# A change to a kernel

A Trainium2 kernel in Tile. Each change is traced through the code before it is run; then its result is given, and at the end why.

## The inputs

From the reference program:

~~~python
D_MODEL = 1024
BATCH = 1
SEQ = 256
DEPTH = 1
CTX_LEN = 256
GRID_W = 64
N_HEADS = 8
HEAD_DIM = 64
D_ATTN = N_HEADS * 2 * HEAD_DIM
D_HYENA = D_MODEL
SHORT_CONV = 3
FILTER_EMB = 33
FILTER_ORDER = 64
DECAY_TARGET = 1e-2
FAST_DECAY_PCT = 0.3
SLOW_DECAY_PCT = 1.5
D_FF = 2816
ROPE_THETA = 10000.0
Q_BLOCK = 128
N_MOD = 9
N_PROJ = 3 * D_HYENA + 3 * D_ATTN + 2 * D_MODEL
SPLITS = (3 * D_HYENA, 3 * D_HYENA + D_ATTN, 3 * D_HYENA + 2 * D_ATTN, 3 * D_HYENA + 3 * D_ATTN)
EPS = 1e-6
RWKV_HEAD = 64
RWKV_HEADS = 8
RWKV_DIM = RWKV_HEADS * RWKV_HEAD
W_LORA = 64
A_LORA = 64
G_LORA = 128
DECAY_SCALE = math.exp(-0.5)
LNX_EPS = 64e-5
ATT_HEADS = 8
ATT_KV_HEADS = 2
ATT_HEAD = 64
ATT_DIM = ATT_HEADS * ATT_HEAD
KV_DIM = ATT_KV_HEADS * ATT_HEAD
WINDOW = 128
BLOCK = 128
NEG_INF = -1e30
N_EXPERTS = 16
CAPACITY_FACTOR = 2
EXPERT_FF = 1024
NORM_EPS = 1e-6
RWKV_COLS = 3 * RWKV_DIM + G_LORA + 2 * W_LORA + 2 * A_LORA
_drawn_inputs = setup_inputs
def setup_inputs(seed=0):
    out = dict(first_inputs(seed))
    for name, value in second_inputs(seed + 1).items():
        if name != "x":
            out[name + "_2"] = value
    return out
def setup_inputs(seed=0):
    import zlib
    import numpy as np
    out = dict(_drawn_inputs(seed))
    spreads = {}
    factors = {'norm_g': 3.218,
     'hy_conv_b': 47.46,
     'filt_b1': 5.152,
     'filt_b2': 4.894,
     'filt_b3': 3.166,
     'filt_freq': 8.0,
     'lambda_q1': 5.025,
     'lambda_k1': 7.134,
     'subln_g': 92.349,
     'w_up_f_2': 3.54,
     'w_up_b_2': 3.886,
     'k_k_2': 200.0,
     'ln_x_b_2': 7.825,
     'attn_sink_2': 14.864,
     'a_up_f_2': 2.703,
     'a_up_b_2': 2.935,
     'k_a_2': 3.783,
     'ln_x_w_2': 2.955}
    for name, (base, spread) in spreads.items():
        noise = np.random.default_rng([zlib.crc32(name.encode()), seed]).standard_normal(out[name].shape)
        drawn = base * np.exp(spread * noise) if base else spread * noise
        out[name] = jnp.asarray(drawn.astype(out[name].dtype))
    for name, factor in factors.items():
        out[name] = (out[name] * factor).astype(out[name].dtype)
    return out
~~~

## The kernel

This version passes the check below. Parts that the changes do not touch are left out, as marked.

~~~python
import itertools
import math
from contextlib import ExitStack
import numpy as np
import concourse.bass as bass
import concourse.tile as tile
from concourse import mybir
F32 = mybir.dt.float32
F32R = mybir.dt.float32r
BF16 = mybir.dt.bfloat16
U32 = mybir.dt.uint32
I32 = mybir.dt.int32
# ... lines 13 to 17 left out
D = 1024
KT = 8
FF = 2816
FF_PARTS = (4, 4, 4, 4, 2, 4)
EPS = 1e-6
TWO_PI_HI = 6.28125
TWO_PI_LO = 2.0 * math.pi - 6.28125
ROUND = 12582912.0
DECAY = math.exp(-0.5)
# ... lines 27 to 35 stand in the diff
    ("c", 8), ("c_ctx", 8), ("b_ada", 72), ("norm_g", 48), ("hy_conv_w", 72), ("hy_conv_b", 24),
    ("hy_bias", 8), ("subln_g", 1), ("norm_mix_g_2", 8), ("mu_prev_2", 15), ("mu_next_2", 15),
    ("a0_f_2", 4), ("a0_b_2", 4), ("k_k_2", 4), ("k_a_2", 4), ("r_k_2", 4), ("ln_x_w_2", 4), ("ln_x_b_2", 4),
    ("norm_ffn_g_2", 8),
]
_PVO = {}
_n = 0
for _name, _w in _PV:
# ... lines 44 to 46 left out
class Net:
    def __init__(self, tc, A, out, tap=None):
# ... lines 49 to 52 left out
        self.psum_pool("ps1", mm=3, at=3, aux=2)
# ... lines 54 to 60 left out
        self.junk = self.cst.tile([128, 1], F32, name="junk")
        self.eps = self.cst.tile([128, 1], F32, name="eps")
        nc.vector.memset(self.eps, EPS)
    def pool(self, name, bufs, space=None, side=None, es=None):
# ... lines 65 to 75 left out
        self.ps = self.pool(name, 1, space=PSUM, es=self.psx)
    def pt(self, tag, shape):
        return self.ps.tile(shape, F32, name=tag, tag=tag, bufs=self.banks[tag])
# ... lines 79 to 81 left out
    def mm(self, shape):
        return self.pt("mm", shape)
    def at(self, shape):
        return self.pt("at", shape)
    def aux(self, shape):
        return self.pt("aux" if "aux" in self.banks else "a0", shape)
# ... lines 88 to 93 left out
    def weights(self, src, ring=False):
        nc = self.nc
        kt, cols = src.shape[1:]
        raw = self.raw_tile() if ring else self.wp.tile([128, kt, cols], F32, name="raw", tag="raw", bufs=self.n_raw)
        nc.sync.dma_start(out=raw, in_=src)
# ... lines 99 to 101 left out
        for k in range(0, kt, n):
            self.split(raw[:, k:k + n], hi[:, k:k + n], lo[:, k:k + n])
# ... lines 104 to 107 left out
    def mm3(self, ps, w, x, first, last):
# ... lines 109 to 111 left out
        nc.tensor.matmul(out=ps, lhsT=w[1], rhs=x[0], start=False, stop=last)
    def gemm(self, *args, **kw):
        for _ in self.gemm_steps(*args, **kw):
            pass
    def gemm_steps(self, src, x, n, consume, c0=0, c1=None, steps=1, ring=False):
        i = 0
        for c in range(c0, src.shape[0] if c1 is None else c1):
            hi, lo = self.weights(src[c], ring)
            kt, w = src.shape[2:]
            for m in range(w // 128):
                ps = self.mm([128, n])
                s = slice(m * 128, m * 128 + 128)
                for k in range(kt):
                    self.mm3(ps, (hi[:, k, s], lo[:, k, s]), (x[0][:, k, :], x[1][:, k, :]), k == 0, k == kt - 1)
                    if k < kt - 1 and (k + 1) % (kt // steps) == 0:
# ... lines 127 to 130 left out
    @staticmethod
    def run(steps):
        for _ in steps:
            pass
    @staticmethod
    def weave(main, side, per=1):
        for _ in main:
            for _ in range(per):
                next(side, None)
    def square_sum(self, x, out, table=False):
        nc = self.nc
        junk = self.wk.tile([128, 512], BF16, name="sqj", tag="sqj", bufs=1)
        nc.scalar.activation(out=junk[:, 0:x.shape[-1]], in_=x, func=AF.Square, accum_out=out)
        if table:
            nc.scalar.activation(out=self.junk, in_=junk[:, 0:1], func=AF.Sqrt)
    def rstd(self, parts):
        nc = self.nc
        r = self.wk.tile([128, 1], F32, name="rstd", tag="rstd", bufs=6)
        if parts.shape[-1] > 1:
            nc.vector.tensor_reduce(out=r, in_=parts, axis=AX.X, op=ALU.add)
            parts = r
        nc.scalar.activation(out=r, in_=parts, func=AF.Sqrt, scale=1.0 / D, bias=self.eps)
        nc.vector.reciprocal(out=r, in_=r)
        return r
    def stats(self, n=1):
        return [self.wk.tile([128, 4], F32, name="stat", tag="stat", bufs=8) for _ in range(n)]
    def diagonal(self, col, pool=None):
        d = (pool or self.wk).tile([128, 128], F32, name="diag", tag="diag", bufs=4 if pool else DIAG)
        self.nc.vector.tensor_scalar(out=d, in0=self.ident, scalar1=col, scalar2=None, op0=ALU.mult)
        return d
    def row(self, a, pool, tag):
        nc = self.nc
        out = []
        for n in range(2):
            out.append(pool.tile([128, 512], F32, name="row", tag=tag, bufs=2))
            ps = self.aux([128, 512])
# ... lines 167 to 172 left out
        for tt, d in enumerate(diag):
            self.nc.tensor.matmul(out=ps[:, tt * 128:tt * 128 + 128], lhsT=s[tt][:, k * 128:k * 128 + 128], rhs=d, start=True, stop=True)
    def ada_start(self):
        nc = self.nc
        self.sc = self.wk.tile([128, 8, 2], F32, name="sc")
        for v, nm in enumerate(("c", "c_ctx")):
            nc.scalar.activation(out=self.sc[:, :, v], in_=self.p(nm, 0, 8), func=AF.Silu)
        self.mods = self.wk.tile([128, 72, 2], F32, name="mods")
        self.nlam = self.wk.tile([128, 1], F32, name="nlam")
    def ada_raw(self, chunk, q, half, pool, bufs):
        raw = pool.tile([128, 4, 256], F32, name="araw", tag="araw", bufs=bufs)
        self.nc.sync.dma_start(out=raw, in_=self.A["w_ada"][chunk * 4 + q, :, half * 4:half * 4 + 4, :])
        return raw
    def ada_pe(self, chunk, q, pool):
        nc = self.nc
        ps = self.at([2, 256])
        for half in range(2):
            raw = self.ada_raw(chunk, q, half, pool, 10)
            for k in range(4):
                nc.tensor.matmul(out=ps, lhsT=self.sc[:, half * 4 + k, :], rhs=raw[:, k, :], start=(half + k == 0),
                                 stop=(half * 4 + k == 7))
        row = pool.tile([2, 256], F32, name="arow", tag="arow", bufs=2)
        nc.vector.tensor_copy(out=row, in_=ps)
        pc = self.mm([128, 2, 2])
        for m in range(2):
            nc.tensor.matmul(out=pc[:, m, :], lhsT=row[:, m * 128:m * 128 + 128], rhs=self.ident[0:2, 0:2], start=True, stop=True)
# ... lines 199 to 205 stand in the diff
            for v, acc in enumerate(accs):
                ps = self.aux([128, 2])
                for m in range(2):
                    nc.tensor.matmul(out=ps[:, m:m + 1], lhsT=acc[:, m * 128:m * 128 + 128], rhs=self.ones[:, 0:1],
                                     start=True, stop=True)
                o = chunk * 8 + q * 2
                nc.vector.tensor_tensor(out=self.mods[:, o:o + 2, v], in0=ps, in1=self.p("b_ada", o, 2), op=ALU.add)
# ... lines 213 to 219 stand in the diff
                        if half + k == 0:
                            nc.vector.tensor_scalar(out=acc, in0=raw[:, k, :], scalar1=c, scalar2=None, op0=ALU.mult)
                        else:
                            nc.vector.scalar_tensor_tensor(out=acc, in0=raw[:, k, :], scalar=c, in1=acc, op0=ALU.mult, op1=ALU.add)
                if half and late:
                    finish(*late.pop())
                yield
            late.append((chunk, q, accs))
        finish(*late.pop())
        yield
    def pre_coef(self, v, g, scale):
        a = self.wk.tile([128, 8], F32, name="coef", tag="coef", bufs=2)
        self.nc.vector.scalar_tensor_tensor(out=a, in0=self.mods[:, scale * 8:scale * 8 + 8, v], scalar=1.0,
                                            in1=self.p("norm_g", g * 8, 8), op0=ALU.add, op1=ALU.mult)
        return a
    def post_row(self, pool, tag, v, g, gate, factor):
        a = self.wk.tile([128, 8], F32, name="coef", tag="coef", bufs=2)
        self.nc.vector.scalar_tensor_tensor(out=a, in0=self.mods[:, gate * 8:gate * 8 + 8, v], scalar=factor,
                                            in1=self.p("norm_g", g * 8, 8), op0=ALU.mult, op1=ALU.mult)
        return self.row(a, pool, tag)
    def postnorm(self, s, y, sums, squares):
        nc = self.nc
        for tt in range(2):
            r = self.rstd(sums[tt])
            for n in range(2):
                c = slice(n * 512, n * 512 + 512)
                nc.vector.scalar_tensor_tensor(out=s[tt][:, c], in0=y[:, tt, c], scalar=r, in1=s[tt][:, c], op0=ALU.mult, op1=ALU.add)
                if squares:
                    self.square_sum(s[tt][:, c], squares[tt][:, n:n + 1])
                yield
    def prenorm(self, s, v, g, shift, scale, squares, h):
        nc = self.nc
        a = self.pre_coef(v, g, scale)
        diag = [self.diagonal(self.rstd(squares[tt][:, 0:2])) for tt in range(2)]
        yield
        for k in range(KT):
            ps = self.at([128, T])
            self.turned(ps, s, k, diag)
            t = self.wk.tile([128, T], F32, name="nt", tag="nt", bufs=3)
# ... lines 259 to 265 left out
    def ffn_hidden(self, l, h, y, n, pl, side=iter(())):
# ... lines 267 to 269 left out
        for part, nt in enumerate(FF_PARTS):
            hid = [pl.tile([128, nt, n], F32R, name=f"hid{i}", tag=f"hid{i}") for i in "hl"]
            for j in range(0, nt, 2):
# ... lines 273 to 275 left out
                for i, w in enumerate((wg, wu)):
                    for m in range(2):
                        ps = self.pt(("mm", "at")[i], [128, n])
# ... lines 279 to 284 left out
                        else:
                            nc.vector.tensor_tensor(out=a[m], in0=a[m], in1=ps, op=ALU.mult)
                            self.split(a[m], hid[0][:, j + m, :], hid[1][:, j + m, :])
                        next(side, None)
            done += nt
            if part == len(FF_PARTS) - 1:
                return hid
            for c in range(2):
                w = self.weights(self.A[f"w_ff_out{l}{part}"][c])
                for tt in range(n // 128):
                    ps = self.out_tile(hid, w, tt)
                    o = y[:, tt, c * 512:c * 512 + 512]
                    if part == 0:
                        nc.scalar.copy(out=o, in_=ps)
                    else:
                        nc.vector.tensor_tensor(out=o, in0=o, in1=ps, op=ALU.add)
                    next(side, None)
    def out_tile(self, hid, w, tt):
        ps = self.mm([128, 512])
        n = hid[0].shape[1]
        t = slice(tt * 128, tt * 128 + 128)
        for k in range(n):
            self.mm3(ps, (hid[0][:, k, t], hid[1][:, k, t]), (w[0][:, k, :], w[1][:, k, :]), k == 0, k == n - 1)
        return ps
    def ffn_last(self, w, hid, y, t0, row, sums):
        nc = self.nc
        for c in range(2):
            for tt in range(2):
                ps = self.out_tile(hid, w[c], t0 + tt)
                o = y[:, t0 + tt, c * 512:c * 512 + 512]
                nc.vector.tensor_tensor(out=o, in0=o, in1=ps, op=ALU.add)
                self.square_sum(o, sums[tt][:, c:c + 1], c + tt == 0)
                nc.vector.tensor_tensor(out=o, in0=o, in1=row[c], op=ALU.mult)
                yield
    def first_ffn(self):
        nc = self.nc
        self.wk_es = ExitStack()
        self.wk = self.pool("wk", 1, side="left", es=self.wk_es)
        self.sx = self.cst.tile([128, 2, D], F32, name="sx")
        self.xs = [self.sx[:, tt, :] for tt in range(2)]
        self.weight_pool(3, 2)
        self.filt_es = ExitStack()
        pf = self.pool("filt", 1, side="left", es=self.filt_es)
        self.h_es = ExitStack()
        hp = self.pool("h", 1, side="right", es=self.h_es)
        pair = lambda: [hp.tile([128, KT, 2 * T], F32R, name=f"h{q}", tag=f"h{q}") for q in "hl"]
        self.pair = pair
        cut = [slice(0, T), slice(T, 2 * T)]
        part = lambda x, i: [q[:, :, cut[i]] for q in x]
        self.u = pf.tile([128, KT, T], F32, name="u")
        self.x1 = [pf.tile([128, T], F32, name=f"x1{m}") for m in range(2)]
        es = ExitStack()
        pl = self.pool("ffn0", 1, es=es, side="right")
        yt = pl.tile([128, 4, D], F32, name="y")
        y = yt.rearrange("p a d -> p (a d)").rearrange("p (k t) -> p k t", k=KT)
# ... lines 340 to 345 stand in the diff
            for i, q in enumerate((1, 0)):
                self.ada_pe(q, 0, tmp)
                nc.sync.dma_start(out=(self.sx, ctx)[i], in_=self.A["xc"][i])
            for i in range(2):
                sums = self.stats(2)
                for tt in range(2):
                    for n in range(2):
                        self.square_sum(x[2 * i + tt][:, n * 512:n * 512 + 512], sums[tt][:, n:n + 1], n + tt == 0)
                diag += [self.diagonal(self.rstd(st[:, 0:2]), tmp) for st in sums]
            h = pair()
            for q in range(4):
                for k in (2 * q, 2 * q + 1):
                    ps = self.mm([128, 2 * T])
                    self.turned(ps, x, k, diag)
                    if k % 2:
# ... lines 361 to 369 stand in the diff
                                               op0=ALU.add, op1=ALU.mult)
                for j in range(2):
                    k = 2 * q + j
                    for i in range(2):
                        t = self.wk.tile([128, T], F32, name="nt", tag="nt", bufs=3)
                        nc.scalar.activation(out=t, in_=y[:, k, cut[i]], func=AF.Identity, scale=a[:, j, i:i + 1],
                                             bias=self.mods[:, k, i:i + 1])
                        self.split(t, h[0][:, k, cut[i]], h[1][:, k, cut[i]])
        pl = self.pool("ffn0h", 1, es=es, side="right")
        items = [(ch, q, 2 if ch < 5 else 1) for ch in range(2, 9) for q in range(4)]
        h3 = pf.tile([64, T], F32, name="h3")
        side = itertools.chain(self.ada_steps(items, pl), self.filter_mlp(pl, h3), self.filters(pl, pf, h3))
        hid = self.ffn_hidden(0, h, yt, 2 * T, pl, side)
        for _ in side:
            pass
        ctx = []
        for tt in range(2):
            ctx.append(pl.tile([128, D], F32, name="ctx", tag="araw", bufs=2))
            nc.sync.dma_start(out=ctx[tt], in_=self.A["xc"][1, :, tt])
        def norms(i, sums):
            s = (self.xs, ctx)[i]
            sq = self.stats(2)
            yield from self.postnorm(s, yt[:, 2 * i:2 * i + 2, :], sums, sq)
            yield from self.prenorm(s, i, 2, 3, 4, sq, part(self.h, i))
        w = [self.weights(self.A[f"w_ff_out0{len(FF_PARTS) - 1}"][c]) for c in range(2)]
        sums = self.stats(4)
        self.run(self.ffn_last(w, hid, yt, 0, self.post_row(pl, "act", 0, 1, 2, 0.5), [x[:, 0:2] for x in sums[0:2]]))
        self.h = pair()
        row = self.post_row(pl, "act", 1, 1, 2, 0.5)
        self.weave(norms(0, [x[:, 0:2] for x in sums[0:2]]), self.ffn_last(w, hid, yt, 2, row, [x[:, 0:2] for x in sums[2:4]]))
        side = norms(1, [x[:, 0:2] for x in sums[2:4]])
        for g in range(2):
            self.weave(self.mixer_z(g), side, 4)
        for _ in side:
            pass
        es.close()
    def filters(self, pl, pf, h3):
        dft = [self.dft_table(pl, i) for i in range(2)]
        self.tcol = pl.tile([128, 2], F32, name="tcol")
        self.nc.scalar.dma_start(out=self.tcol, in_=self.A["tcol"])
        self.hy = [([pf.tile([128, 2, 512], F32, name=f"K{i}{n}") for i in "rs"], pf.tile([128, 4], F32, name=f"rn{n}"))
                   for n in range(2)]
        yield
        for n in range(4):
            yield from self.hyena_filter(pl, h3, n, dft)
    def dft_table(self, pl, i, eng=None):
        raw = pl.tile([128, 2, T], F32, name="dftr", tag="dec", bufs=1)
        self.nc.scalar.dma_start(out=raw, in_=self.A["dft"][:, i])
        t = [pl.tile([128, 2, T], F32R, name=f"dft{i}{q}") for q in "hl"]
        self.split(raw, t[0], t[1], eng)
        return t
    def filter_mlp(self, pl, h3):
        nc = self.nc
        tmp = lambda nm: pl.tile([128, 256], F32, name=nm, tag=nm, bufs=1)
        f = pl.tile([128, 2, 256], F32, name="w4", tag="w4").rearrange("p a b -> p (a b)")[0:64, 0:208]
        nc.scalar.dma_start(out=f, in_=self.A["fpk"])
        z = tmp("habs0")[0:33]
        nc.scalar.dma_start(out=z, in_=self.A["zT"])
        a, n = tmp("habs1")[0:64], tmp("delta")[0:64]
        h = z
        for i in range(3):
            ps = self.aux([64, T])
# ... lines 432 to 440 left out
            h = tmp("dec")[0:64] if i < 2 else h3
            nc.scalar.activation(out=h, in_=a, func=AF.Sin)
            yield
        pr = tmp("delta")[0:64, 0:2]
# ... lines 445 to 447 left out
        ps = self.aux([128, 2])
        nc.tensor.matmul(out=ps, lhsT=self.ones[0:64, :], rhs=pr, start=True, stop=True)
        e = tmp("habs1")[:, 0:2]
# ... lines 451 to 454 left out
    def hyena_filter(self, pl, h3, n, dft):
# ... lines 456 to 458 left out
        part = lambda nm: [pl.tile([128, 2, 256], F32R, name=f"{nm}{i}", tag=f"{nm}{i}") for i in "hl"]
        tmp = lambda nm: pl.tile([128, 256], F32, name=nm, tag=nm, bufs=1)
        hp, hm = part("ya"), part("yb")
        dl = tmp("delta")
# ... lines 463 to 465 left out
        ab = []
        for mt in range(2):
            dec = tmp("dec")
            nc.scalar.activation(out=dec, in_=dl, func=AF.Exp, scale=self.tcol[:, mt:mt + 1])
            ps = self.aux([128, 2, 256])
# ... lines 471 to 475 left out
            a, b = tmp(f"habs{mt}"), tmp("hsum")
# ... lines 477 to 479 left out
            ab.append(a)
            for dst, op in ((hp, ALU.add), (hm, ALU.subtract)):
                b = tmp("hsum")
# ... lines 483 to 487 left out
        psn = self.aux([128, 2])
        for j in range(2):
            for mt in range(2):
                nc.tensor.matmul(out=psn[:, j:j + 1], lhsT=ab[mt][:, j * 128:j * 128 + 128], rhs=self.ones[:, 0:1],
# ... lines 492 to 494 left out
        for ft in range(2):
            ps = self.aux([128, 2, 256])
# ... lines 497 to 505 left out
    def hyena_conv(self, pl, n, dft, u, ypre):
# ... lines 507 to 509 left out
        part = lambda nm: [pl.tile([128, 2, 512], F32R, name=f"{nm}{i}", tag=f"{nm}{i}") for i in "hl"]
        ut = part("ut")
        for tt in range(2):
# ... lines 513 to 561 left out
    def mixer_z(self, g):
# ... lines 563 to 569 left out
        yield from self.gemm_steps(self.A["w_in"], hx, T, keep, 4 + g, 5 + g)
        yield from self.gemm_steps(self.A["w_in"], hx, T, mul, 8 + g, 9 + g)
    def mixer(self):
# ... lines 573 to 576 left out
        with ExitStack() as es:
            pl = self.pool("mix", 1, es=es, side="right")
            yh = [pl.tile([128, KT, T], F32R, name=f"yh{i}", tag=f"yh{i}") for i in "hl"]
            with ExitStack() as es2:
# ... lines 581 to 587 left out
                for g in range(2, 4):
                    self.weave(self.mixer_z(g), convs[0], 2)
                side = itertools.chain(*convs)
                self.weave(self.gemm_steps(w, hx, T, lambda m, ps: self.short_conv(ps, m, x0[:, m, :]), 0, 4), side, 2)
                for _ in side:
# ... lines 593 to 600 left out
            o = [p2.tile([128, KT, T], F32R, name=f"o{i}") for i in "hl"]
# ... lines 602 to 606 left out
            values = lambda: [pa.tile([128, 4, 256], F32R, name=f"v{q}", tag=f"v{q}", bufs=2) for q in "hl"]
            def kvq(g, kk, qq, v):
                hi, lo = self.weights(w[16 + g])
                for m in range(2):
# ... lines 611 to 616 left out
                    t = [pa.tile([128, 2 * T], F32R, name=f"k{q}", tag=f"k{q}", bufs=3) for q in "hl"]
# ... lines 618 to 621 left out
                def q_done(m, ps):
                    t = [pa.tile([128, T], F32R, name=f"q{q}", tag=f"q{q}", bufs=3) for q in "hl"]
                    self.rope(pa, ps, rope[:, 0:2, :], t[0], t[1])
                    qq.append(t)
                yield from self.gemm_steps(w, hx, T, q_done, 12 + g, 13 + g)
# ... lines 627 to 636 left out
            for g in range(4):
                kk, qq, v = [], [], []
                self.weave(kvq(g, kk, qq, v), side)
                for _ in side:
# ... lines 641 to 643 left out
            for _ in range(2):
                for q in "hl":
# ... lines 646 to 649 left out
            self.weave(self.gemm_steps(w, hx, T, gates_done, 24, 32), side, 1)
            for _ in side:
# ... lines 652 to 656 left out
            def da_done(m, ps):
                t = self.wk.tile([128, T], F32, name="da", tag="nt", bufs=3)
# ... lines 659 to 664 left out
            row = self.post_row(pl, "row", 0, 3, 5, 1.0)
            sums = self.stats(2)
            for c in range(4):
                hi, lo = self.weights(self.A["w_o"][c])
                o = slice(c * 256, c * 256 + 256)
                for tt in range(2):
                    ps = self.mm([128, 256])
                    t = slice(tt * 128, tt * 128 + 128)
                    for k in range(KT):
                        self.mm3(ps, (mix[0][:, k, t], mix[1][:, k, t]), (hi[:, k, :], lo[:, k, :]), k == 0, k == KT - 1)
                    self.square_sum(ps, sums[tt][:, c:c + 1], c + tt == 0)
                    nc.vector.tensor_tensor(out=y[:, tt, o], in0=ps, in1=row[c // 2][:, c % 2 * 256:c % 2 * 256 + 256], op=ALU.mult)
            self.squares = self.stats(2)
            self.run(self.postnorm(self.xs, y, sums, self.squares))
        self.h_es.close()
    def second_ffn(self):
        self.weight_pool(4, 3)
        with ExitStack() as es:
            pl = self.pool("ffn1", 1, es=es, side="right")
            h = [pl.tile([128, KT, T], F32R, name=f"h{q}") for q in "hl"]
            self.run(self.prenorm(self.xs, 0, 4, 6, 7, self.squares, h))
            y = pl.tile([128, 2, D], F32, name="y")
            hid = self.ffn_hidden(1, h, y, T, pl)
            w = [self.weights(self.A[f"w_ff_out1{len(FF_PARTS) - 1}"][c]) for c in range(2)]
            sums = [x[:, 0:2] for x in self.stats(2)]
            self.run(self.ffn_last(w, hid, y, 0, self.post_row(pl, "row", 0, 5, 8, 0.5), sums))
            self.squares = self.stats(2)
            self.run(self.postnorm(self.xs, y, sums, self.squares))
    def attend(self, pa, qq, kk, v, g, o):
        nc = self.nc
        raw_o = pa.tile([128, 2, T], F32, name="rawo", tag="rawo", bufs=1)
        psq = self.aux([128, 2, T])
        for m in range(2):
            q, k = qq[m], kk[m]
            pT = [pa.tile([128, 4, T], F32R, name=f"pT{i}", tag=f"pT{i}", bufs=2) for i in "hl"]
            for qt in range(2):
                st = pa.tile([128, 4], F32, name="st", tag="st", bufs=4)
                p = []
                for mp in range(2):
# ... lines 704 to 725 left out
            sq = self.wk.tile([128, T], F32, name="sq", tag="nt", bufs=3)
            nc.scalar.activation(out=sq, in_=raw_o[:, m, :], func=AF.Square)
            nc.tensor.matmul(out=psq[:, m, :], lhsT=self.ones, rhs=sq, start=True, stop=True)
# ... lines 729 to 734 left out
    def plain_norm(self, s, squares, g, h):
        nc = self.nc
        diag = [self.diagonal(self.rstd(squares[tt][:, 0:2])) for tt in range(2)]
        for k in range(KT):
            ps = self.pt(("a0", "a1")[k % 2], [128, T])
# ... lines 740 to 743 left out
    def block2(self):
        nc = self.nc
        A = self.A
        self.psum_pool("ps2", mm=2, a0=2, a1=2, a2=1, a3=1)
# ... lines 748 to 750 left out
        h = [ph.tile([128, KT, T], F32R, name=f"h2{q}") for q in "hl"]
        gates = ph.tile([128, 16, T], F32, name="gates")
        self.weight_pool(2, 2)
        with ExitStack() as es2:
# ... lines 755 to 759 left out
            with ExitStack() as es3:
# ... lines 761 to 765 left out
                self.plain_norm(self.xs, self.squares, self.p("norm_mix_g_2", 0, 8), h)
# ... lines 767 to 778 left out
                self.weave(self.gemm_steps(A["w2_rkv"], h, T, shift(4), 4, 8), side, 2)
                side = itertools.chain(side, self.rwkv_keys(ur))
                self.weave(self.gemm_steps(A["w2_rkv"], h, T, shift(8), 8, 12), side, 2)
                side = itertools.chain(side, self.rwkv_values(ur))
                self.weave(self.gemm_steps(A["w2_rkv"], h, T, shift(0), 0, 4), side, 2)
                for _ in side:
# ... lines 785 to 803 left out
        self.raw = self.pool("moe_raw", 1, side="right", es=self.raw_es)
# ... lines 805 to 814 left out
        with ExitStack() as es2:
            pr = self.pool("proj", 1, es=es2, side="right")
            mg = [pr.tile([128, KT, T], F32R, name=f"mg{q}") for q in "hl"]
# ... lines 818 to 829 left out
            self.logits = lg = [self.pt(f"a{tt}", [128, 16]) for tt in range(2)]
            def logits(c, tt):
                ps = self.pt(f"a{2 + tt}", [128, 2, 128])
# ... lines 833 to 837 left out
                sq = pr.tile([128, T], F32, name="sq2", tag="sq2", bufs=2)
                nc.scalar.activation(out=sq, in_=x, func=AF.Square, accum_out=self.ss[:, tt, c:c + 1])
                if c + tt == 0:
                    nc.scalar.activation(out=self.junk, in_=sq[:, 0:1], func=AF.Sqrt)
# ... lines 842 to 879 left out
    def rwkv_rates(self, pr, ul):
# ... lines 881 to 889 left out
        for d in range(2):
            r = slice(64 * d, 64 * d + 64)
            for tt in range(2):
                ps = self.pt("a1", [128, 512])
# ... lines 894 to 897 left out
        for p in range(4):
            for d in range(2):
                r = slice(64 * d, 64 * d + 64)
                ps = self.pt("a1", [128, T])
# ... lines 902 to 905 left out
    def rwkv_keys(self, ur):
        nc = self.nc
        kk = self.kkn
        for p in range(4):
            nc.vector.tensor_scalar(out=kk[:, p, :], in0=ur[:, 4 + p, :], scalar1=self.p("k_k_2", p), scalar2=None, op0=ALU.mult)
            sq = self.wk.tile([128, T], F32, name="sq", tag="nt", bufs=3)
            nc.scalar.activation(out=sq, in_=kk[:, p, :], func=AF.Square)
            ps = self.pt("a0", [128, T])
            nc.tensor.matmul(out=ps, lhsT=self.rc[:, 4, :], rhs=sq, start=True, stop=True)
            t = self.wk.tile([128, T], F32, name="nt", tag="nt", bufs=3)
# ... lines 916 to 920 left out
    def rwkv_values(self, ur):
        nc = self.nc
        for p in range(4):
            ps = self.pt("a2", [128, 4, 64])
# ... lines 925 to 930 left out
    def lanes(self, pl, ur, q, kv, fill):
        nc = self.nc
        slots = []
        for i in range(4):
            L = {"i": i}
# ... lines 936 to 938 left out
            for nm in ("ab", "ak", "hb", "hk", "bt", "kt"):
                L[nm] = pl.tile([128, 4, 64], F32, name=f"{nm}{i}")
            for nm, shape in (("W", [128, 2, T]), ("kr", [128, 2, T]), ("Wv", [128, T]), ("t0", [128, T]), ("t1", [128, T]),
# ... lines 942 to 947 left out
        def step():
            nonlocal done
            for _ in fill:
                done += 1
                break
        def attend(L, j):
# ... lines 954 to 957 left out
            yield from self.banded(L, j, q, kv)
# ... lines 959 to 965 left out
        while jobs or any(active):
            for i in range(4):
                if active[i] is None and jobs and n >= 4 * i:
                    active[i] = jobs.pop(0)(slots[i])
                if active[i] is not None:
                    try:
                        next(active[i])
# ... lines 973 to 981 left out
    def lane(self, L, p, d, ur):
        nc = self.nc
        r64 = self.r64
        PS = lambda shape: self.pt(f"a{L['i']}", shape)
        c4 = lambda x: x.rearrange("p (c t) -> p c t", c=4)
        W, kr, Wv, t0, t1 = (L[x] for x in ("W", "kr", "Wv", "t0", "t1"))
        kb, rb = c4(kr[:, 0, :]), c4(kr[:, 1, :])
        bb, kh, ab, ak, hb, hk, bt, kt = (L[x] for x in ("bb", "kh", "ab", "ak", "hb", "hk", "bt", "kt"))
        wl, wm, f = L["sm"][:, 0:4], L["sm"][:, 4:8], L["sm"][:, 8:12]
        last = 63 if d == 0 else 0
        ps = PS([128, 2, T])
        for tt in range(2):
# ... lines 994 to 998 left out
        nc.scalar.activation(out=wm, in_=ps[:, 1, 63 - last::64], func=AF.Exp, scale=DECAY)
        nc.vector.tensor_copy(out=wl, in_=W[:, 0, last::64])
# ... lines 1001 to 1007 left out
        nc.vector.tensor_tensor(out=t0, in0=a, in1=kk, op=ALU.mult)
        yield
        nc.vector.tensor_tensor(out=t0, in0=t0, in1=Wv, op=ALU.mult)
# ... lines 1011 to 1013 left out
        for dst, src in ((bb, t0), (kh, t1)):
# ... lines 1015 to 1017 left out
        for src, strict, incl in ((bb, ab, hb), (kh, ak, hk)):
# ... lines 1019 to 1021 left out
            for q, dst in ((0, strict), (1, incl)):
                m = r64[:, 2 * d + q, :].unsqueeze(1).broadcast_to([128, 4, 64])
                nc.vector.tensor_tensor(out=dst, in0=ps[:, :, q, :], in1=m, op=ALU.mult)
                if dst is ab:
                    nc.vector.tensor_tensor(out=ab, in0=ab, in1=r64[:, 4, :].unsqueeze(1).broadcast_to([128, 4, 64]), op=ALU.add)
# ... lines 1027 to 1036 left out
        ps = PS([128, 2, 4, 64])
# ... lines 1038 to 1045 left out
        yield from self.inverse(L, d)
        TT = c4(W[:, 1, :])
        Z, U = c4(Wv), c4(t0)
# ... lines 1049 to 1068 left out
        ps = PS([128, 4, 64])
# ... lines 1070 to 1079 left out
    def mm_heads(self, ps, w, x, start=True, stop=True):
        for r in HEADS:
            self.nc.tensor.matmul(out=ps[r], lhsT=w[r], rhs=x[r], start=start, stop=stop)
    def inverse(self, L, d):
        nc = self.nc
        PS = lambda: self.pt(f"a{L['i']}", [128, 4, 64])
        c4 = lambda x: x.rearrange("p (c t) -> p c t", c=4)
        mask = lambda i: self.r64[:, i, :].unsqueeze(1).broadcast_to([128, 4, 64])
        ab, N, NT, P = L["ab"], c4(L["W"][:, 0, :]), c4(L["W"][:, 1, :]), c4(L["Wv"])
# ... lines 1089 to 1095 left out
        nc.vector.tensor_tensor(out=P, in0=ab, in1=mask(5), op=ALU.mult)
        nc.vector.tensor_reduce(out=cp, in_=P.rearrange("p u (b t) -> p u t b", b=8), axis=AX.X, op=ALU.add)
        X = L["t0"].rearrange("p (u s t) -> p u s t", u=4, s=8)
        nc.vector.tensor_tensor(out=X, in0=cp.unsqueeze(2).broadcast_to([128, 4, 8, 8]),
                                in1=self.d8.unsqueeze(1).unsqueeze(3).broadcast_to([128, 4, 8, 8]), op=ALU.mult)
        ps = self.pt(f"a{L['i']}", [128, 4, 8, 8])
# ... lines 1102 to 1116 left out
        ps = self.pt(f"a{L['i']}", [64, 4, 128])
# ... lines 1118 to 1122 left out
        for level in range(3):
            nc.vector.tensor_tensor(out=P, in0=products(ab, N), in1=mask(6 + level), op=ALU.mult)
# ... lines 1125 to 1129 left out
    def rwkv_out(self, L, p, ur):
        nc = self.nc
        rc = self.rc
        PS = lambda shape: self.pt(f"a{L['i']}", shape)
# ... lines 1134 to 1139 left out
        sq = L["t0"].rearrange("p (c t) -> p c t", c=4)
        nc.scalar.activation(out=sq, in_=y, func=AF.Square)
        nc.vector.tensor_reduce(out=var, in_=sq, axis=AX.X, op=ALU.add)
# ... lines 1143 to 1146 left out
        ps = PS([128, T])
# ... lines 1148 to 1151 left out
        t, b = L["t0"], L["t1"]
# ... lines 1153 to 1159 left out
        ps = PS([128, T])
# ... lines 1161 to 1163 left out
        ps = PS([128, T])
# ... lines 1165 to 1174 left out
    def banded_values(self, pl, kv, L):
        nc = self.nc
        ps = self.pt(f"a{L['i']}", [128, 2, 128])
        for tt in range(2):
            nc.tensor.transpose(out=ps[:, tt, :], in_=kv[:, 1, tt * 128:tt * 128 + 128], identity=self.ident)
        nc.scalar.copy(out=self.v2, in_=ps)
    def banded(self, L, j, q, kv):
        nc = self.nc
        PS = lambda shape: self.pt(f"a{L['i']}", shape)
# ... lines 1184 to 1214 left out
    def moe(self):
        nc = self.nc
        A = self.A
        es = ExitStack()
        pm = self.pool("moe", 1, es=es, side="right")
        x4 = self.x4
        E, CAP = 16, 32
        col = pm.tile([128, 2, 8], F32, name="col")
        self.sp = self.pool("moe_split", 1, es=es, side="left")
        self.raw2 = self.pool("moe_raw2", 1, es=es, side="left")
# ... lines 1225 to 1232 stand in the diff
            nc.scalar.activation(out=self.junk, in_=ss[:, 1, 0:1], func=AF.Exp, scale=-1.0)
            nc.vector.reciprocal(out=ss[:, 0, :], in_=ss[:, 1, :])
            ss = ss[:, 0, :]
            st = pr.tile([128, 2, 2], F32, name="rst")
            for tt in range(2):
                nc.vector.tensor_reduce(out=st[:, 0, tt:tt + 1], in_=self.logits[tt], axis=AX.X, op=ALU.max, negate=True)
            nc.vector.tensor_tensor(out=st[:, 0, :], in0=st[:, 0, :], in1=ss, op=ALU.mult)
            aff = pr.tile([128, 2, E], F32, name="aff")
# ... lines 1241 to 1244 left out
            last = nc.vector.tensor_tensor(out=aff, in0=aff, in1=st[:, 1, :].unsqueeze(2).broadcast_to([128, 2, E]), op=ALU.mult)
            self.busy(WARM[4])
# ... lines 1247 to 1258 left out
            for tt in range(2):
                hf = pr.tile([128, D], F32, name="hf", tag=("P2", "hf")[tt])
                for p in range(4):
                    if p % 2 == 0:
                        s = slice(p * 256, p * 256 + 512)
                        with self.tc.issue_after(last.ins) if tt else ExitStack():
                            nc.vector.tensor_scalar(out=hf[:, s], in0=x4[:, tt, s], scalar1=ss[:, tt:tt + 1], scalar2=None, op0=ALU.mult)
                    self.split(hf[:, p * 256:p * 256 + 256], h[p][:, 0, tt], h[p][:, 1, tt], nc.gpsimd)
            P = pr.tile([128, 2, 4, E, 8], F32R, name="P2", tag="P2")
            rows = {}
            def gather(p, rds):
                if p not in rows:
                    rows[p] = [self.pt(tag, [128, 4, E, 8]) for tag in (("mm", "mm"), ("a0", "a0"), ("a1", "a1"), ("a2", "a3"))[p]]
# ... lines 1272 to 1276 left out
                                stop=(q + tt == 2)))
            for rd in range(4):
                s = slice(rd * 8, rd * 8 + 8)
                nc.vector.max(out=val[:, s], in_=at)
                nc.vector.max_index(out=iu[:, s], in_max=val[:, s], in_values=at)
                if rd < 3:
                    nc.vector.match_replace(out=at, in_to_replace=val[:, s], in_values=at, imm_value=-1.0)
                nc.vector.tensor_copy(out=top[:, 0, s], in_=iu[:, s])
# ... lines 1285 to 1293 stand in the diff
                    for tt in range(2):
                        nc.scalar.activation(out=d[:, tt], in_=ps, func=AF.Abs, bias=self.iota[:, T + 2 + tt:T + 3 + tt])
                    nc.scalar.activation(out=P[:, :, rd], in_=d, func=AF.Relu, scale=-1.0, bias=self.ones[:, 0:1])
                else:
                    for tt in range(2):
                        nc.vector.tensor_scalar(out=P[:, tt, rd], in0=ps, scalar1=self.iota[:, T + tt:T + tt + 1], scalar2=None,
                                                op0=ALU.is_equal)
            for p in (1, 2):
# ... lines 1302 to 1309 left out
            ps = self.pt("a2", [64, 16])
            nc.tensor.transpose(out=ps, in_=top.rearrange("p a s -> p (a s)"), identity=self.ident[0:16, 0:16])
            nc.vector.tensor_copy(out=tc, in_=ps)
            ps = self.pt("a3", [128, 2, 16])
# ... lines 1314 to 1318 left out
        self.psum_pool("psm", eps=3, pt=1, acc00=1, acc01=1, acc10=1, acc11=1)
        pe = self.pool("experts", 1, es=es, side="left")
        acc = [[self.pt(f"acc{tt}{n}", [128, 512]) for n in range(2)] for tt in range(2)]
        gus = {}
        yss = {}
        def gate_up(e):
# ... lines 1325 to 1329 left out
            for m, nm in enumerate(("exp_w_gate_2", "exp_w_up_2")):
                yield from self.expert_mm(A[nm], e, lambda k: xe[:, k], gu[HEADS[m]])
        def hidden(e):
            gu = gus.pop(e)
            pt = self.pt("pt", [128, KT, 2, CAP])
            for f in range(KT):
                nc.tensor.matmul(out=pt[:, f], lhsT=gu[:, f * 128:f * 128 + 128], rhs=self.stack[:, 0:2 * CAP], start=True, stop=True)
            a = pe.tile([128, KT, CAP], F32, name="ea", tag="ea")
            nc.scalar.activation(out=a, in_=pt[:, :, 0, :], func=AF.Silu)
            if e == E - 1:
                nc.scalar.activation(out=self.junk, in_=self.ones[:, 0:1], func=AF.Sqrt, bias=a[:, 0, 0:1])
            nc.vector.tensor_tensor(out=a, in0=a, in1=pt[:, :, 1, :], op=ALU.mult)
            hid = pe.tile([128, KT, 2, CAP], F32R, name="ehid", tag="ehid", bufs=BUFS)
            self.split(a, hid[:, :, 0, :], hid[:, :, 1, :])
            return hid
# ... lines 1345 to 1360 left out
        def begin(s, *tags):
            sums[s.start] = [self.pt(tag, [128, 256]) for tag in tags]
            for tt in range(2):
                nc.tensor.matmul(out=sums[s.start][tt], lhsT=self.ident, rhs=x4[:, tt, s], start=True, stop=False)
        def finish(q, s):
            for tt in range(2):
                ps = sums[s.start][tt]
                nc.tensor.matmul(out=ps, lhsT=sc[:, tt * 128:tt * 128 + 128], rhs=yss[7][:, s], start=False, stop=True)
                nc.scalar.activation(out=sq[:, 0:s.stop - s.start], in_=ps, func=AF.Square, accum_out=self.ss[:, tt, q:q + 1])
                nc.vector.tensor_tensor(out=x4[:, tt, s], in0=ps, in1=gfin[:, s], op=ALU.mult)
        self.run(gate_up(0))
        for e in range(E):
            if e + 1 < E:
                ahead = gate_up(e + 1)
                next(ahead)
# ... lines 1376 to 1382 left out
            hid = hidden(e)
            self.run(ahead)
            down = self.expert_mm(A["exp_w_down_2"], e, lambda k: hid[:, k], yss[e // 2][HEADS[e % 2]], e == E - 1)
            if e + 1 < E:
                self.run(down)
        sc = slots(7)
        gfin, sq = [self.raw_tile().rearrange("p k c -> p (k c)") for _ in range(2)]
        nc.gpsimd.dma_start(out=gfin, in_=A["gfin"][0:1].partition_broadcast(128))
        sums = {0: [acc[0][0], acc[1][0]]}
        parts = slice(0, 512), slice(512, 768), slice(768, 1024)
        begin(parts[1], "pt", "eps")
        begin(parts[2], "acc01", "acc11")
        for n, _ in enumerate(down):
# ... lines 1396 to 1403 left out
        nc.scalar.activation(out=r, in_=r, func=AF.Sqrt, scale=1.0 / D, bias=self.eps)
        nc.vector.reciprocal(out=r, in_=r)
        for s in (slice(0, 512), slice(512, 1024)):
            x = x4[:, 0, s]
            nc.vector.tensor_scalar(out=x, in0=x, scalar1=r[:, 0:1], scalar2=None, op0=ALU.mult)
            nc.sync.dma_start(out=self.out[0, 0:128, s], in_=x)
            x = x4[:, 1, s]
            nc.scalar.activation(out=x, in_=x, func=AF.Copy, scale=r[:, 1:2])
# ... lines 1412 to 1419 stand in the diff
        n = next(self.count) - RAW - 12
        pool, bufs = (self.raw, RAW) if n < 0 or n % (RAW + RAW2) >= RAW2 else (self.raw2, RAW2)
        return pool.tile([128, 4, 256], F32, name="raw", tag="raw", bufs=bufs)
    def expert_mm(self, src, e, x, out, last=False):
        nc = self.nc
        for n in range(4):
            ps = self.pt("eps", [64, 256])
            k0 = 0
            for kt in LAST if last and n == 3 else (4, 4):
                raw = self.raw_tile()[:, 0:kt, :]
                nc.sync.dma_start(out=raw, in_=src[4 * e + n][:, k0:k0 + kt, :])
                hi = self.sp.tile([128, 4, 256], F32R, name="whi", tag="whi", bufs=NSPLIT)
                lo = self.sp.tile([128, 4, 256], F32R, name="wlo", tag="wlo", bufs=NLOW)
                self.split(raw, hi[:, 0:kt], lo[:, 0:kt])
# ... lines 1434 to 1453 left out
def layout(inputs):
    I = {k: np.asarray(v) for k, v in inputs.items()}
# ... lines 1456 to 1541 left out
def kernel(**inputs):
    import concourse.bacc as bacc
    from concourse.bass_utils import run_bass_kernel_spmd
    nc = bacc.Bacc("TRN2", target_bir_lowering=False, num_devices=1)
    arrays = {k: np.ascontiguousarray(v) for k, v in layout(inputs).items()}
    aps = {k: nc.dram_tensor(k, v.shape, mybir.dt.from_np(v.dtype), kind="ExternalInput").ap() for k, v in arrays.items()}
# ... lines 1548 to 1552 left out
~~~

## The check

Each version is built for the chip and then run in the instruction-level simulator with its race detector on. The run must end, and the outputs must be finite and agree with the reference within bounds. A version can fail by a data race, a semaphore race, a deadlock, NaN or inf, wrong values, a read of memory that it has not written, or a refusal by the build. The simulator fills memory that was never written with NaN and refuses most reads of bytes that still belong to an earlier tile. Tile gives a tile its slot at its first write; tiles of one tag take their slots in the order in which the code first writes them, while other ready work may be reordered; a deadlock over slots is found when the kernel is built. The race detector takes semaphore waits and drains, with what follows from them, as order. Queue order serves between TensorE's matmuls and transposes, except in the row-tile case below; on another engine it does not order a compute instruction's write after an earlier compute instruction's read, whatever the distance. It also counts as data races, when nothing orders them, two engines on one PSUM bank and 32-partition quadrant, reads included; two matmuls from different row tiles of one tiling mode into one bank and quadrant; and two Pool instructions in which different Q7 cores both read or both write the same 16 partitions, the cores being counted from each operand's start partition. A wait on an engine's compute instruction covers its earlier compute instructions. Most reads of SBUF or PSUM bytes last written under another tensor's name are refused, padding included.

## Change 1, to the kernel above

~~~diff
--- before.py
+++ after.py
@@ -27,9 +27,12 @@
 RAW, RAW2, NSPLIT, NLOW = 27, 8, 3, 3
 BUFS = 1
 DIAG = 2
+START = 9
+ADAN = 1, 1, 1, 0
+ADA = ((1, 3), (0, 3))
 CUT = 512
 LAST = 4, 2, 2
-WARM = 7, 2, 2, 0, 4
+WARM = 4, 4, 0, 8, 4
 FILL, FILL_RATE = 4, 0.3
 HEADS = (slice(0, 64), slice(64, 128))
 _PV = [
@@ -199,7 +202,7 @@
         o = chunk * 8 + q * 2
         nc.vector.tensor_tensor(out=self.mods[:, o:o + 2, :], in0=pc,
                                 in1=self.p("b_ada", o, 2).unsqueeze(2).broadcast_to([128, 2, 2]), op=ALU.add)
-    def ada_steps(self, items, pool):
+    def ada_steps(self, items, pool, bufs=2):
         nc = self.nc
         late = []
         def finish(chunk, q, accs):
@@ -213,7 +216,7 @@
         for chunk, q, nv in items:
             accs = [pool.tile([128, 256], F32, name="acc", tag="acc", bufs=4) for _ in range(nv)]
             for half in range(2):
-                raw = self.ada_raw(chunk, q, half, pool, 2)
+                raw = self.ada_raw(chunk, q, half, pool, bufs)
                 for v, acc in enumerate(accs):
                     for k in range(4):
                         c = self.sc[:, half * 4 + k, v:v + 1]
@@ -340,6 +343,8 @@
         self.ada_start()
         with ExitStack() as es2:
             tmp = self.pool("start", 1, es=es2, side="right")
+            self.warm(tmp)
+            self.busy(START)
             ctx = tmp.tile([128, 2, D], F32, name="ctx")
             x = self.xs + [ctx[:, tt, :] for tt in range(2)]
             diag = []
@@ -361,9 +366,13 @@
                         nc.scalar.copy(out=y[:, k, :], in_=ps)
                     else:
                         nc.vector.tensor_copy(out=y[:, k, :], in_=ps)
-                if q:
-                    self.ada_pe(1, q, tmp)
-                    self.ada_pe(0, q, tmp)
+                for i in (1, 0):
+                    if (i, q) not in ADA and q:
+                        self.ada_pe(i, q, tmp)
+                if q == 0:
+                    steps = self.ada_steps([(*x, 2) for x in ADA], tmp, 10)
+                for _ in range(ADAN[q]):
+                    next(steps, None)
                 a = self.wk.tile([128, 2, 2], F32, name="coef", tag="coef", bufs=2)
                 nc.vector.scalar_tensor_tensor(out=a, in0=self.mods[:, 8 + 2 * q:10 + 2 * q, :], scalar=1.0,
                                                in1=self.p("norm_g", 2 * q, 2).unsqueeze(2).broadcast_to([128, 2, 2]),
@@ -1225,8 +1234,7 @@
         self.left = None
         with ExitStack() as es2:
             pr = self.pool("route", 1, es=es2, side="right")
-            self.idle = pr.tile([128, 512], BF16, name="idle")
-            nc.gpsimd.memset(self.idle, 1.0)
+            self.warm(pr)
             ss = pr.tile([128, 2, 2], F32, name="rr")
             nc.vector.tensor_reduce(out=ss[:, 0, :], in_=self.ss, axis=AX.X, op=ALU.add)
             nc.scalar.activation(out=ss[:, 1, :], in_=ss[:, 0, :], func=AF.Sqrt, scale=1.0 / D, bias=self.eps)
@@ -1285,9 +1293,12 @@
                 sel = sels[rd % 2]
                 nc.vector.tensor_tensor(out=sel, in0=top[:, 0, s].unsqueeze(1).broadcast_to([16, E, 8]),
                                         in1=self.slotmask.rearrange("p (e s) -> p e s", e=E), op=ALU.mult)
-                self.busy(WARM[rd])
+                if rd == 0:
+                    self.busy(WARM[3])
                 ps = self.pt(("a2", "a3")[rd % 2], [128, E, 8])
                 self.tc.keep_in_program_order(nc.tensor.matmul(out=ps, lhsT=self.ones[0:16, :], rhs=sel, start=True, stop=True))
+                if rd < 3:
+                    self.busy(WARM[rd])
                 if rd == 2:
                     gather(0, slice(0, 2))
                 if rd < 3:
@@ -1412,8 +1423,11 @@
             nc.scalar.dma_start(out=self.out[0, 128:256, s], in_=x)
         es.close()
         self.raw_es.close()
+    def warm(self, pool):
+        self.idle = pool.tile([128, 512], BF16, name="idle")
+        self.nc.gpsimd.memset(self.idle, 1.0)
     def busy(self, n):
-        ps = self.pt("a0", [128, 512])
+        ps = self.aux([128, 512])
         for _ in range(n):
             self.tc.keep_in_program_order(self.nc.tensor.matmul(out=ps, lhsT=self.idle[:, 0:128], rhs=self.idle, start=True, stop=True))
     def raw_tile(self):
~~~

### Trace

1. The diff, hunk by hunk.
   - Constants: adds `START = 9`, `ADAN = 1, 1, 1, 0` and `ADA = ((1, 3), (0, 3))`; `WARM` becomes `4, 4, 0, 8, 4`.
   - `ada_steps` takes `bufs=2`, passed to `ada_raw` for tag "araw".
   - `first_ffn`: `self.warm(tmp)` and `self.busy(START)` add an `idle` tile in pool "start" and nine matmuls into tag "aux".
   - The q loop: the `ada_pe` calls skip pairs in `ADA`; a generator `steps` over those pairs is advanced `ADAN[q]` times. This touches tags "araw", "acc" and "aux", and `self.mods`.
   - `moe`: the idle tile and memset become `self.warm(pr)`.
   - Routing loop: `busy` moves after the `sel` matmul, and `busy(WARM[3])` stays before it at rd 0.
   - `warm` is new, and `busy` takes its PSUM tile from `self.aux` in place of tag "a0".

2. Does `busy` find a valid bank in both places? `aux` is `self.pt("aux" if "aux" in self.banks else "a0", shape)`. In `first_ffn` the pool is `psum_pool("ps1", mm=3, at=3, aux=2)`, so the tag is "aux". In the routing part the pool is "ps2" with `a0=2` and no "aux", so the tag is "a0" as before. The [128, 512] F32 output is 2 KiB per partition, exactly one bank. The operands are `self.idle[:, 0:128]` and `self.idle`, both BF16 in SBUF, with K = 128, M = 128 and N = 512. Legal, and closed by the `aux` line.

3. Who writes `idle` before it is read? `warm` allocates it and runs `self.nc.gpsimd.memset(self.idle, 1.0)` over the whole tile, and `busy(START)` follows. GpSimd writes SBUF here, not PSUM. Tile derives the wait from the tile access. Pool "start" closes at the end of `es2`, and the next `busy` comes after `warm(pr)` has rebound `self.idle` to a tile of "route", so no stale tile is named. Closed.

4. Can the "aux" tiles collide with later users? Two slots exist and nothing reads the busy result, so a slot is released once its matmuls are done. A later "aux" tile that gets this slot takes it after that release. Each busy matmul has `start=True, stop=True`, so no open group in that bank can lose its written bits: live tiles do not share a bank. Closed.

5. Routing loop by hand. At rd 0, `busy(8)`, then the "a2" matmul, then `busy(4)`. At rd 1, the "a3" matmul, then `busy(4)`. At rd 2, the "a2" matmul, then `busy(0)`, which emits no instruction, so its PSUM tile is never first written and takes no slot. At rd 3, the "a3" matmul alone. `gather(0, ...)` uses tags "mm", "mm"; the "a0" rows belong to p = 1, which comes later in the code than every busy. With `a0=2` slots and busy tiles nobody reads, both slots come free. Closed.

6. Does the comprehension `[(*x, 2) for x in ADA]` clobber the list `x` used by `self.turned(ps, x, k, diag)`? A comprehension has its own scope, and the list is built at once, giving items (1, 3, 2) and (0, 3, 2). Closed.

7. Which pairs does `ada_pe` still cover? Before the loop, `for i, q in enumerate((1, 0)): self.ada_pe(q, 0, tmp)` does chunks 1 and 0 at q 0. In the loop at q = 1 and 2 the test `(i, q) not in ADA and q` holds, so chunks 1 and 0 are done. At q = 3 both (1, 3) and (0, 3) are in `ADA`, so neither is done. Columns `o = chunk * 8 + q * 2` are therefore left to the generator for mods 14:16 and 6:8.

8. Does the generator reach its writes in time? Its structure is printed:
   - Within each item, each half ends with `if half and late: finish(*late.pop())` and then `yield`.
   - After both halves comes `late.append((chunk, q, accs))`.
   - After all items comes `finish(*late.pop())` and a last `yield`.

   Trips of `next(steps, None)`:
   - q = 0, `ADAN[0]` = 1: item (1, 3), half 0; four multiply-accumulate steps for each of two accs; yield.
   - q = 1, `ADAN[1]` = 1: item (1, 3), half 1; `late` is empty, so no `finish`; yield.
   - q = 2, `ADAN[2]` = 1: `late` receives (1, 3); item (0, 3), half 0; `half` is 0, so no `finish`; yield.
   - q = 3, `ADAN[3]` = 0: no call.

   `finish` for (1, 3) would need the fourth call, and `finish` for (0, 3) the fifth. Only three are made.

9. Could another line finish the generator? The q loop continues with the `a` computation and the `nt` activations, all printed, and then leaves the `with`. After that `side` is bound to a new `ada_steps(items, pl)` with `ch in range(2, 9)`, which writes mods columns 16 and up. `steps` is not named again in those lines. An unexhausted Python generator emits nothing when dropped. No printed line writes mods[:, 14:16] or mods[:, 6:8].

10. Are those columns read? At q = 3, `in0=self.mods[:, 8 + 2 * q:10 + 2 * q, :]` is mods[:, 14:16, :], read by a VectorE `scalar_tensor_tensor`. Next, for k = 6 and 7, `bias=self.mods[:, k, i:i + 1]` reads mods[:, 6] and mods[:, 7] on ScalarE. `self.mods` is allocated in `ada_start` as a [128, 72, 2] tile of pool "wk", and no memset of it is printed. The tile has a slot, because other columns are written by `ada_pe`, so the build need not object to the tile as a whole. The bytes of these four columns have no writer, so the read is of unwritten memory on every schedule.

11. Slots in pool "start". "araw" is asked for with bufs 10 by both `ada_pe` and `ada_steps`, so the tag has one count. The four "acc" tiles fit `bufs=4`; those never finished are written and simply released. No slot wait is left open. Space grows by 1 KiB for `idle` and 4 KiB for the accs.

12. Weighing. The warm-up matmuls, the tag change in `busy` and the moved calls close. The certain fault is the count in `ADAN`: three advances of a generator that writes mods only on its fourth and fifth. At q = 3 VectorE reads mods[:, 14:16] and then ScalarE reads mods[:, 6:8], none of them ever written. That first read is of unwritten bytes; if it were let through, the NaN fill would spread into h and the output. The forecast is a refused or flagged read of unwritten memory, with NaN as the second possible label.

Verdict before the run: it reads memory that it has not written, or goes out of bounds (chance of passing: 2 in 100).

### Result

The version read memory that it had not written, or went out of bounds.

~~~text
RuntimeError: Attempt to read data for sbuf tensor mods_93 (id: 17) accessed memory that's uninitialized
~~~

## Trying a fix

Steps 8 to 10 found this fault: the message's `mods_93` is `self.mods`, whose columns 6:8 and 14:16 have no writer. The repair can supply two more advances of `steps` before the reads at q = 3; the last entry of `ADAN` is one place for them.

~~~diff
--- before.py
+++ after.py
@@ -29,5 +29,5 @@
 DIAG = 2
 START = 9
-ADAN = 1, 1, 1, 0
+ADAN = 1, 1, 1, 2
 ADA = ((1, 3), (0, 3))
 CUT = 512
~~~

At q = 3 the fourth advance finishes (1, 3) and the fifth finishes (0, 3), before the coefficient and the bias are read. All eight halves of both chunks' columns are then written. The four "acc" tiles fit `bufs=4`, and `finish` takes two "aux" tiles per item, one after another, each freed by its add. What remains is whether pool "start" fits beside the other pools, which left-out lines hide, and a later fault that the first one hid; both look unlikely. Chance of passing: 90 in 100.

The patched version passed the check.

The pass confirms that two more advances cure the fault; the patched version was not run on a chip. All of the change stays, but the last two advances and both `finish` calls now fall together just before the q = 3 coefficient, less spread than over earlier q. In the forecast, "All eight halves" is wrong: they are eight (chunk, q) pairs of two columns each. The space of pool "start" sufficed.

## Why change 1 failed

The deciding rule is Python's: statements after the last yield that was reached emit nothing, and a generator dropped there raises no error. The simulator's refusal of unwritten reads then exposes the gap. Before the change, `if q:` called `ada_pe` directly for both chunks at every q from 1 to 3, so no write hung on a count.

A chip would be harmed too (not run): by the code, the missing modulation values feed `a` and the bias of the activations that build `h`, so whatever SBUF held would enter the result.

The trace in hindsight. The forecast was right. Step 8 decided it; steps 7 and 10 tied the missing writes to their columns and to their reads at q = 3. The recount agrees: 1 * 8 + 3 * 2 = 14, 0 * 8 + 3 * 2 = 6, and 1 + 1 + 1 + 0 = 3, where the patched version has 1 + 1 + 1 + 2 = 5.

Step 9 spoke for the printed lines only. The message gives no columns, but the pass after a change of one count bears the step out. Step 12's doubt between a refused read and spreading NaN is settled in favour of the refused read. Step 11 formed no pool total; both runs show that the tiles fit.

To carry over. When work moves from direct calls into a generator advanced by a table of counts, list its yields, find the call on which each result is actually written, and check that the counts reach that call before the first read.
